# Start-up of the mixer: small loads moved to the sync queue, coefficients turned in two steps, rotary and decay preparation moved later

A Trainium2 kernel in raw Bass, reviewed for correctness before it was run.

## The reference

~~~python
import jax, jax.numpy as jnp
from jax import lax
import numpy as np
D_MODEL = 2048
BATCH = 1
SEQ = 256
DEPTH = 1
HEAD_DIM = 128
N_MLSTM_HEADS = D_MODEL // 2 // HEAD_DIM
N_RET_HEADS = D_MODEL // 2 // HEAD_DIM
D_MLSTM = N_MLSTM_HEADS * HEAD_DIM
D_RET = N_RET_HEADS * HEAD_DIM
D_MIX = D_MLSTM + D_RET
D_PROJ = 4 * D_MLSTM + 2 * N_MLSTM_HEADS + 4 * D_RET
CHUNK = 128
CONV_WIDTH = 4
ROPE_BASE = 10000.0
D_FF = -(-(8 * D_MODEL) // (3 * 256)) * 256
NORM_EPS = 1e-6
kernel_name = "hybrid_mlstm_retention_sandwich_block"
SPLITS = list(np.cumsum([D_MLSTM, D_MLSTM, D_MLSTM, D_MLSTM, N_MLSTM_HEADS, N_MLSTM_HEADS, D_RET, D_RET, D_RET]))
def rmsnorm(x, g):
    xf = x.astype(jnp.float32)
    y = xf * lax.rsqrt(jnp.mean(xf * xf, axis=-1, keepdims=True) + NORM_EPS)
    return (y * g.astype(jnp.float32)).astype(x.dtype)
def head_rmsnorm(h, g):
    B, S, H, D = h.shape
    y = h * lax.rsqrt(jnp.mean(h * h, axis=-1, keepdims=True) + NORM_EPS)
    return y.reshape(B, S, H * D) * g.astype(jnp.float32)
def causal_dwconv(u, w, b):
    C = u.shape[-1]
    out = lax.conv_general_dilated(u, w.astype(u.dtype)[:, None, :], window_strides=(1,),
                                   padding=[(CONV_WIDTH - 1, 0)],
                                   dimension_numbers=("NWC", "WIO", "NWC"),
                                   feature_group_count=C)
    return out + b.astype(u.dtype)
def split_heads(t, H):
    B, S, _ = t.shape
    return t.reshape(B, S, H, HEAD_DIM)
def rotary(t, positions):
    D = t.shape[-1]
    inv_freq = ROPE_BASE ** (-jnp.arange(0, D, 2, dtype=jnp.float32) / D)
    ang = positions.astype(jnp.float32)[..., None] * inv_freq
    cos, sin = jnp.cos(ang)[:, :, None, :], jnp.sin(ang)[:, :, None, :]
    t1, t2 = t[..., : D // 2], t[..., D // 2:]
    return jnp.concatenate([t1 * cos - t2 * sin, t2 * cos + t1 * sin], axis=-1)
def to_chunks(t):
    B, S, H, D = t.shape
    return t.reshape(B, S // CHUNK, CHUNK, H, D).transpose(0, 3, 1, 2, 4)
def gate_chunks(t):
    B, S, H = t.shape
    return t.reshape(B, S // CHUNK, CHUNK, H).transpose(0, 3, 1, 2)
def from_chunks(t):
    B, H, NC, L, D = t.shape
    return t.transpose(0, 2, 3, 1, 4).reshape(B, NC * L, H, D)
def mlstm_chunkwise(q, k, v, i_pre, f_pre):
    B, S, H, D = q.shape
    q, k, v = to_chunks(q), to_chunks(k) * (D ** -0.5), to_chunks(v)
    ig = gate_chunks(i_pre)
    b = jnp.cumsum(gate_chunks(jax.nn.log_sigmoid(f_pre)), axis=-1)
    b_last = b[..., -1]
    w_end = b_last[..., None] - b + ig
    def step(carry, inp):
        C, n, m = carry
        kc, vc, wc, bl = inp
        m_new = jnp.maximum(bl + m, wc.max(-1))
        decay = jnp.exp(bl + m - m_new)
        a = jnp.exp(wc - m_new[..., None])[..., None] * kc
        C_new = decay[..., None, None] * C + jnp.einsum("bhld,bhle->bhde", a, vc)
        n_new = decay[..., None] * n + a.sum(axis=2)
        return (C_new, n_new, m_new), (C, n, m)
    init = (jnp.zeros((B, H, D, D), jnp.float32), jnp.zeros((B, H, D), jnp.float32),
            jnp.zeros((B, H), jnp.float32))
    xs = (jnp.moveaxis(k, 2, 0), jnp.moveaxis(v, 2, 0), jnp.moveaxis(w_end, 2, 0), jnp.moveaxis(b_last, 2, 0))
    _, (C0, n0, m0) = lax.scan(step, init, xs)
    C0 = jnp.moveaxis(C0, 0, 2)
    n0 = jnp.moveaxis(n0, 0, 2)
    m0 = jnp.moveaxis(m0, 0, 2)
    causal = jnp.tril(jnp.ones((CHUNK, CHUNK), dtype=bool))
    log_d = jnp.where(causal, b[..., :, None] - b[..., None, :] + ig[..., None, :], -jnp.inf)
    log_inter = b + m0[..., None]
    m_row = jnp.maximum(log_inter, log_d.max(-1))
    dmat = jnp.exp(log_d - m_row[..., None])
    inter_scale = jnp.exp(log_inter - m_row)
    s = jnp.einsum("bhcld,bhcsd->bhcls", q, k) * dmat
    num = inter_scale[..., None] * jnp.einsum("bhcld,bhcde->bhcle", q, C0) + jnp.einsum("bhcls,bhcse->bhcle", s, v)
    den = inter_scale * jnp.einsum("bhcld,bhcd->bhcl", q, n0) + s.sum(-1)
    h = num / jnp.maximum(jnp.abs(den), jnp.exp(-m_row))[..., None]
    return from_chunks(h)
def retention_chunkwise(q, k, v):
    B, S, H, D = q.shape
    log_gamma = jnp.log(1.0 - jnp.exp2(-5.0 - jnp.arange(H, dtype=jnp.float32)))
    q, k, v = to_chunks(q), to_chunks(k) * (D ** -0.5), to_chunks(v)
    idx = jnp.arange(CHUNK, dtype=jnp.float32)
    rel = idx[:, None] - idx[None, :]
    decay_mask = jnp.where(rel >= 0, jnp.exp(log_gamma[:, None, None] * jnp.maximum(rel, 0.0)), 0.0)
    scores = jnp.einsum("bhcld,bhcsd->bhcls", q, k) * decay_mask[None, :, None]
    o_intra = jnp.einsum("bhcls,bhcse->bhcle", scores, v)
    key_decay = jnp.exp(log_gamma[:, None] * (CHUNK - 1 - idx))
    U = jnp.einsum("bhcld,bhcle->bhcde", k * key_decay[None, :, None, :, None], v)
    chunk_decay = jnp.exp(log_gamma * CHUNK)[None, :, None, None]
    def step(R, u):
        return chunk_decay * R + u, R
    _, R0 = lax.scan(step, jnp.zeros((B, H, D, D), jnp.float32), jnp.moveaxis(U, 2, 0))
    R0 = jnp.moveaxis(R0, 0, 2)
    query_decay = jnp.exp(log_gamma[:, None] * (idx + 1.0))
    o_inter = jnp.einsum("bhcld,bhcde->bhcle", q * query_decay[None, :, None, :, None], R0)
    return from_chunks(o_intra + o_inter)
def setup_inputs(seed: int = 0) -> dict:
    key = jax.random.key(seed)
    ks = jax.random.split(key, 20)
    f32 = jnp.float32
    def nrm(k, shape, scale):
        return jax.random.normal(k, shape, f32) * scale
    def gain(k, shape):
        return 1.0 + 0.02 * jax.random.normal(k, shape, f32)
    x = jax.random.normal(ks[0], (BATCH, SEQ, D_MODEL), f32)
    start = jax.random.randint(ks[1], (BATCH, 1), 0, 1024, dtype=jnp.int32)
    positions = (start + jnp.arange(SEQ, dtype=jnp.int32)[None, :]).astype(jnp.int32)
    b_fgate = jnp.linspace(3.0, 6.0, N_MLSTM_HEADS, dtype=f32)[None, :] + nrm(ks[7], (DEPTH, N_MLSTM_HEADS), 0.01)
    return {
        "x": x,
        "positions": positions,
        "g_mix_pre": gain(ks[2], (DEPTH, D_MODEL)),
        "w_in": nrm(ks[3], (DEPTH, D_MODEL, D_PROJ), D_MODEL ** -0.5),
        "conv_w": nrm(ks[4], (DEPTH, CONV_WIDTH, 2 * D_MLSTM), CONV_WIDTH ** -0.5),
        "conv_b": nrm(ks[5], (DEPTH, 2 * D_MLSTM), 0.02),
        "b_igate": nrm(ks[6], (DEPTH, N_MLSTM_HEADS), 0.1),
        "b_fgate": b_fgate,
        "g_mlstm_head": gain(ks[8], (DEPTH, D_MLSTM)),
        "g_ret_head": gain(ks[9], (DEPTH, D_RET)),
        "w_out": nrm(ks[10], (DEPTH, D_MIX, D_MODEL), D_MIX ** -0.5),
        "g_mix_post": gain(ks[11], (DEPTH, D_MODEL)),
        "g_ffn_pre": gain(ks[12], (DEPTH, D_MODEL)),
        "w_gate": nrm(ks[13], (DEPTH, D_MODEL, D_FF), D_MODEL ** -0.5),
        "w_up": nrm(ks[14], (DEPTH, D_MODEL, D_FF), D_MODEL ** -0.5),
        "w_down": nrm(ks[15], (DEPTH, D_FF, D_MODEL), D_FF ** -0.5),
        "g_ffn_post": gain(ks[16], (DEPTH, D_MODEL)),
    }
def reference(x, positions, g_mix_pre, w_in, conv_w, conv_b, b_igate, b_fgate, g_mlstm_head, g_ret_head,
              w_out, g_mix_post, g_ffn_pre, w_gate, w_up, w_down, g_ffn_post):
    f32 = jnp.float32
    for l in range(DEPTH):
        h = rmsnorm(x, g_mix_pre[l])
        proj = h @ w_in[l]
        mq, mk, mv, mo, mi, mf, rq, rk, rv, rg = jnp.split(proj, SPLITS, axis=-1)
        qk = jax.nn.silu(causal_dwconv(jnp.concatenate([mq, mk], axis=-1), conv_w[l], conv_b[l]))
        mq, mk = qk[..., :D_MLSTM], qk[..., D_MLSTM:]
        hm = mlstm_chunkwise(split_heads(mq, N_MLSTM_HEADS).astype(f32),
                             split_heads(mk, N_MLSTM_HEADS).astype(f32),
                             split_heads(mv, N_MLSTM_HEADS).astype(f32),
                             (mi + b_igate[l]).astype(f32), (mf + b_fgate[l]).astype(f32))
        hm = head_rmsnorm(hm, g_mlstm_head[l]) * jax.nn.sigmoid(mo.astype(f32))
        rq_h = rotary(split_heads(rq, N_RET_HEADS).astype(f32), positions)
        rk_h = rotary(split_heads(rk, N_RET_HEADS).astype(f32), positions)
        hr = retention_chunkwise(rq_h, rk_h, split_heads(rv, N_RET_HEADS).astype(f32))
        hr = head_rmsnorm(hr, g_ret_head[l]) * jax.nn.silu(rg.astype(f32))
        mix = jnp.concatenate([hm, hr], axis=-1).astype(x.dtype) @ w_out[l]
        x = x + rmsnorm(mix, g_mix_post[l])
        h = rmsnorm(x, g_ffn_pre[l])
        ff = (jax.nn.silu(h @ w_gate[l]) * (h @ w_up[l])) @ w_down[l]
        x = x + rmsnorm(ff, g_ffn_post[l])
    return x
_drawn_inputs = setup_inputs
def setup_inputs(seed=0):
    import zlib
    import numpy as np
    out = dict(_drawn_inputs(seed))
    spreads = {}
    factors = {'conv_b': 2.695,
     'b_igate': 148.377,
     'g_mlstm_head': 57.431,
     'g_ret_head': 48.551,
     'g_mix_post': 3.541,
     'g_ffn_pre': 3.496,
     'g_ffn_post': 53.543}
    for name, (base, spread) in spreads.items():
        noise = np.random.default_rng([zlib.crc32(name.encode()), seed]).standard_normal(out[name].shape)
        drawn = base * np.exp(spread * noise) if base else spread * noise
        out[name] = __import__('jax').numpy.asarray(drawn.astype(out[name].dtype))
    for name, factor in factors.items():
        out[name] = (out[name] * factor).astype(out[name].dtype)
    return out
~~~

## The kernel before

This version passed the check below.

Parts that the change does not touch are left out, as marked.

~~~python
import math
from contextlib import ExitStack
import numpy as np
import concourse.bass as bass
from concourse import mybir
ALU = mybir.AluOpType
ACT = mybir.ActivationFunctionType
F32 = mybir.dt.float32
F32R = mybir.dt.float32r
I32 = mybir.dt.int32
P = 128
SEQ = 256
D = 2048
HD = 128
HEADS = 8
DH = HEADS * HD
D_FF = 5632
KT = D // P
KF = D_FF // P
TT = SEQ // P
CONV = 4
EPS = 1e-6
SCALE = HD ** -0.5
COL_RET = 4 * DH + 2 * HEADS
SUB = 1024
RAW_CHUNKS = 4
AHEAD = 4
R_V = 0
R_IN = R_V + 4
R_OUT = R_IN + 12
R_FF = R_OUT + 4
PAIRS = D_FF // 256
R_DOWN = R_FF + PAIRS
DOWN_SUBS = KF // 2
N_SUBS = 8 * R_DOWN + 4 * DOWN_SUBS
SPLIT_OUT = 2
E_IN = 2
E_OUT = E_IN + 24
E_FF = E_OUT + 4
E_DOWN = E_FF + 2 * PAIRS
C_GPRE, C_GFFN, C_CONVB, C_GHEAD, C_CONVW = 0, 16, 32, 48, 64
# ... lines 42 to 44 left out
ROUND = 1.5 * 2.0 ** 23
LOG_GAMMA = [math.log(1.0 - 2.0 ** (-5.0 - h)) for h in range(HEADS)]
S_SQ, S_VAR, S_SD, S_RSTD = 0, 2, 4, 6
S_PSQ, S_PSUM, S_PVAR, S_PSD, S_PRSTD = 8, 16, 18, 20, 22
S_SPARE = 24
S_HEAD, S_HEAD_COLS = 32, 16
H_DEN, H_RECIP, H_SQ, H_VAR, H_SD, H_RSTD, H_SCALE = range(0, 14, 2)
# ... lines 52 to 57 left out
def later_tiles(s):
    return range(s + 7, s + 9) if s % 2 and s < 8 else ()
def head_at(rnd, s, first):
    for group in range(4):
        n, odd = divmod(8 * (rnd - gate_round(group)) + s - first, 2)
        if not odd and 0 <= n < 4:
            return 4 * group + n
    return None
def unit_at(rnd, s, lag):
    rnd, s = rnd - (lag > s), (s - lag) % 8
    if R_IN <= rnd < R_OUT and s % 4 == 3:
        return (*divmod(rnd - R_IN, 3), s // 4)
    return None
def hybrid_layer(nc, x, positions, g_mix_pre, w_in, conv_w, conv_b, b_igate, b_fgate, g_mlstm_head,
                 g_ret_head, w_out, g_mix_post, g_ffn_pre, w_gate, w_up, w_down, g_ffn_post,
                 inv_freq, out):
    with ExitStack() as ctx:
        def sb(name, shape, dt=F32, stack=ctx):
            return stack.enter_context(nc.sbuf_tensor(name, shape, dt))
        def sem(name):
            return ctx.enter_context(nc.semaphore(name))
        raw = sb("raw", [P, RAW_CHUNKS, 2 * SUB])
        w_hi = sb("w_hi", [P, AHEAD, SUB], F32R)
        w_lo = sb("w_lo", [P, AHEAD, SUB], F32R)
        resid = sb("resid", [P, TT, D])
        columns = sb("columns", [P, 2, P])
        ident, coef = columns[:, 0, :], columns[:, 1, :]
        rms_row = columns[:].rearrange("p a c -> p (a c)")
        right = sb("right", [P, 2, SEQ])
        stat = sb("stat", [P, S_HEAD + 2 * S_HEAD_COLS])
        mixer = ExitStack()
        late = ExitStack()
        mixed = sb("mixed", [P, TT, D], stack=late)
        g_post1 = sb("g_post1", [P, D], stack=late)
        late.close()
        decay = sb("decay", [P, 2 * HEADS, 3 * P], stack=mixer)
        v_sb = sb("v_sb", [P, TT, 2 * HEADS, HD + 1], stack=mixer)
        hT = sb("hT", [P, KT, 2 * SEQ], F32R, stack=mixer)
        start = ExitStack()
        h0 = sb("h0", [P, TT, D], stack=start)
        sel = sb("sel", [HEADS, HEADS, P], stack=start)
        sel_r = sb("sel_r", [HEADS, HEADS, P], F32R, stack=start)
        neg_m = sb("neg_m", [HEADS, 2, SEQ], F32R, stack=start)
        rel = sb("rel", [P, 3 * P], stack=start)
        wg = sb("wg", [P, KT, 2 * HEADS], stack=start)
        wg_both = sb("wg_both", [P, KT, P], F32R, stack=start)
        start.close()
        mixT = sb("mixT", [P, KT, 2 * SEQ], F32R, stack=mixer)
        qT = sb("qT", [P, 4, SEQ], stack=mixer)
        kT = sb("kT", [P, 4, SEQ], stack=mixer)
        gT = sb("gT", [P, 4, SEQ], stack=mixer)
        probs = sb("probs", [P, 3 * P], stack=mixer)
        y = sb("y", [P, 2, TT, HD], stack=mixer)
        pre = sb("pre", [P, 2, SEQ + CONV - 1], stack=mixer)
        cosT = sb("cosT", [P, SEQ], stack=mixer)
        sinT = sb("sinT", [P, SEQ], stack=mixer)
        a_col = sb("a_col", [P, TT, HEADS], stack=mixer)
        floor = sb("floor", [P, TT, 2 * HEADS], stack=mixer)
        vec = sb("vec", [P, 4], stack=mixer)
        mixer.close()
        new = pre[:, :, CONV - 1:]
        spin = gT[:, 0:2, :]
# ... lines 120 to 124 left out
        last.close()
        h2T = sb("h2T", [P, KT, 2 * SEQ], F32R, stack=ffn)
        ff_g = sb("ff_g", [P, 2, SEQ], stack=ffn)
        ff_u = sb("ff_u", [P, 2, SEQ], stack=ffn)
        ctx.callback(ffn.close)
        def row(n):
            return h0[:, n // 8, (n % 8) * SEQ:(n % 8 + 1) * SEQ]
        def gate_halves(c0):
            return wg_both[:, :, c0:c0 + 64].rearrange("p k (a c) -> p k a c", c=32)[:, :, :, 0:HEADS]
        R_RIGHT, R_Z, R_ABS, R_EXP, R_LN, R_A, R_F, R_M, R_NEGM, R_NEGROW, R_ONES,\
            R_LEFT_LO, R_RIGHT_LO = range(13)
        bank = ctx.enter_context(nc.psum_tensor("bank", [P, 8, 512], F32))
        B_S, B_PV, B_T = 4, 5, 7
        B_GATES, B_COEF = 3, 2
        def turned_bank(k, first):
            return 4 + k // 2 % 4 if first else k // 2
        def acc(pair):
            return bank[:, 2 * pair:2 * pair + 2, :]
        def spread(h):
            return bank[:, 4 + h // 2, (h % 2) * SEQ:(h % 2 + 1) * SEQ]
        def pv_out(a):
            return bank[:, B_PV + a % 2, 0:TT * (HD + 1)].rearrange("p (t c) -> p t c", t=TT)
        raw_full = [sem(f"raw_full{n}") for n in range(RAW_CHUNKS)]
        hi_done = sem("hi_done")
        lo_done = sem("lo_done")
        sub_done = sem("sub_done")
        acc_free = sem("acc_free")
        right_ready = sem("right_ready")
        x_in = [sem(f"x_in{t}") for t in range(TT)]
        small_in = sem("small_in")
        wg_in = sem("wg_in")
        post_in = sem("post_in")
        zeroed = sem("zeroed")
        consts = sem("consts")
        dve_step = sem("dve_step")
        sq_done = sem("sq_done")
        var_ready = sem("var_ready")
        sd_ready = sem("sd_ready")
        resid_ready = sem("resid_ready")
        h_ready = sem("h_ready")
        xT_done = sem("xT_done")
        xT_hi = sem("xT_hi")
        xT_lo = sem("xT_lo")
        coef_T = sem("coef_T")
        coef_ready = sem("coef_ready")
        wg_rounded = sem("wg_rounded")
        wg_ready = sem("wg_ready")
# ... lines 172 to 192 left out
        yT_done = sem("yT_done")
        mix_ready = sem("mix_ready")
        mix_hi = sem("mix_hi")
        mix_lo = sem("mix_lo")
        gate_normed = sem("gate_normed")
        silu_done = sem("silu_done")
        gate_scaled = sem("gate_scaled")
        rms_spread = sem("rms_spread")
        ff_ready = sem("ff_ready")
        ff_hi = sem("ff_hi")
        ff_lo = sem("ff_lo")
        stored = sem("stored")
        SMALL = 16 * 10
        CONSTS = 9
        V_HEADS = TT
        V_POST1 = V_HEADS + 2 * HEADS + 1
        V_NORM2 = V_POST1 + TT
        V_POST2 = V_NORM2 + 1
        Q_HEADS = TT
        Q_POST1 = Q_HEADS + TT * 2 * HEADS
        Q_NORM2 = Q_POST1 + 4 * TT
        Q_POST2 = Q_NORM2 + TT
        CHUNKS = 4
        OUT_PARTS = 4
        def pair_of(group, part, u):
            return 4 * group + 2 * part + u
        block = ctx.enter_context(nc.Block())
        @block.sync
        def _(sp):
            def load(rnd, q, src, wait=True):
                if wait:
                    sp.wait_ge(lo_done, 8 * (rnd - 1) + 2 * q + 2)
                k = src.shape[1]
                sp.dma_start(raw[:, q, :].rearrange("p (k c) -> p k c", k=k), src)\
                  .then_inc(raw_full[q], 16)
            def rows(w, k0, n, col, width):
                return w[k0 * P:(k0 + n) * P, bass.ds(col, width)].rearrange("(k p) c -> p k c", p=P)
            for t in range(TT):
                sp.dma_start(resid[:, t, :], x[0, t * P:(t + 1) * P, :]).then_inc(x_in[t], 16)
            for r in range(4):
                for q in range(4):
                    load(r, q, rows(w_in, 8 * (r % 2) + 2 * q, 2, 2 * DH + (r // 2) * COL_RET, 1024),
                         wait=r > 0)
                if r == 1:
                    sp.dma_start(wg[:], rows(w_in, 0, KT, 4 * DH, 2 * HEADS)).then_inc(wg_in, 16)
            with sp.Fori(0, 2) as kind:
                with sp.Fori(0, 2) as half:
                    for n, part in enumerate((0, 1, 3)):
                        for q in range(4):
                            col = COL_RET * kind + 512 * half + (part * DH + (q // 2) * 256)
                            load(6 * kind + 3 * half + (R_IN + n), q,
                                 rows(w_in, 8 * (q % 2), 8, col, 256))
            with sp.Fori(0, 4) as g:
                for q in range(4):
                    load(g + R_OUT, q, rows(w_out, 4 * q, 4, 512 * g, 512))
            with sp.Fori(0, PAIRS) as i:
                for q in range(4):
                    load(i + R_FF, q, rows(w_gate if q < 2 else w_up, 8 * (q % 2), 8, 256 * i, 256))
            for n in range(4 * KF // 4):
                g, k = divmod(n, KF // 4)
                load(R_DOWN + n // 4, n % 4, rows(w_down, 4 * k, 4, 512 * g, 512))
            for t in range(TT):
                for c in range(OUT_PARTS):
                    sp.wait_ge(resid_ready, TT * CHUNKS + OUT_PARTS * t + c + 1)
                    cols = slice(c * D // OUT_PARTS, (c + 1) * D // OUT_PARTS)
                    sp.dma_start(out[0, t * P:(t + 1) * P, cols], resid[:, t, cols]).then_inc(stored, 16)
            sp.wait_ge(stored, 16 * TT * OUT_PARTS)
        @block.gpsimd
        def _(pool):
            pool.memset(ident, 0.0).then_inc(zeroed, 1)
            pool.memset(sel[:], 0.0).then_inc(zeroed, 1)
            pool.iota(rel[:, 0:2 * P], [[1, 2 * P]], base=0, channel_multiplier=-1,
                      allow_small_or_imprecise_dtypes=True).then_inc(zeroed, 1)
            pool.iota(rel[:, 2 * P:3 * P], [[1, P]], base=0, channel_multiplier=-1,
                      allow_small_or_imprecise_dtypes=True).then_inc(zeroed, 1)
            pool.wait_ge(zeroed, 4)
            pool.affine_select(ident, ident, [[-1, P]], ALU.not_equal, 1.0, base=0,
                               channel_multiplier=1).then_inc(consts, 1)
            pool.affine_select(sel[:], sel[:], [[-1, HEADS], [0, P]], ALU.not_equal, 1.0, base=0,
# ... lines 272 to 283 left out
                    block_ = decay[:, h, c * P:(c + 1) * P]
                    ins = pool.affine_select(block_, block_, [[1, P]], ALU.is_ge, 0.0, base=0,
                                             channel_multiplier=-1)
                ins.then_inc(masked, 1)
            pool.wait_ge(probs_ready, 2 * HEADS)
            pool.dma_start(g_post1[:], g_mix_post[0:1, :].partition_broadcast(P)).then_inc(post_in, 16)
            pool.wait_ge(sub_done, 8 * R_DOWN)
            pool.dma_start(g_post2[:], g_ffn_post[0:1, :].partition_broadcast(P)).then_inc(post_in, 16)
        @block.scalar
        def _(act):
            def square_root_table():
                act.activation(stat[:, S_SPARE + 1:S_SPARE + 2], stat[:, S_SPARE:S_SPARE + 1], ACT.Sqrt)
            def hi(rnd, s):
                rnd, s = rnd + s // 8, s % 8
                act.wait_ge(raw_full[s // 2], 16 * (rnd + 1))
                act.activation(w_hi[:, s % AHEAD, :], raw[:, s // 2, (s % 2) * SUB:(s % 2 + 1) * SUB],
                               ACT.Copy).then_inc(hi_done, 1)
            def ahead(rnd, s):
                act.wait_ge(sub_done, 8 * rnd + s + 1)
                hi(rnd, s + AHEAD)
            def root(dst, src, count):
                act.wait_ge(var_ready, count)
                act.activation(dst, src, ACT.Sqrt).then_inc(sd_ready, 1)
            def transposed_hi(dst, gain, banks0, tiles=range(KT), first=False):
                for k in tiles:
                    act.wait_ge(xT_done, banks0 + k // 2 + 1)
                    act.activation(dst[:, k, 0:SEQ],
                                   bank[:, turned_bank(k, first), (k % 2) * SEQ:(k % 2 + 1) * SEQ],
                                   ACT.Copy, scale=coef[:, gain + k:gain + k + 1]).then_inc(xT_hi, 1)
            for src, r0, n in ((g_mix_pre, C_GPRE, 16), (g_ffn_pre, C_GFFN, 16),
                               (conv_b, C_CONVB, 16), (g_mlstm_head, C_GHEAD, 8),
                               (g_ret_head, C_GHEAD + 8, 8)):
                act.dma_start(right[r0:r0 + n, 0, 0:P], src[0, :].rearrange("(r c) -> r c", c=P))\
                  .then_inc(small_in, 16)
            act.dma_start(right[C_CONVW:C_CONVW + 64, 0, 0:P],
                         conv_w[0].rearrange("j (r c) -> (j r) c", c=P)).then_inc(small_in, 16)
            act.dma_start(vec[0:HEADS, 2:3], b_igate[0, :].rearrange("(h o) -> h o", o=1))\
              .then_inc(small_in, 16)
            act.dma_start(vec[32:32 + HEADS, 2:3], b_fgate[0, :].rearrange("(h o) -> h o", o=1))\
              .then_inc(small_in, 16)
            act.dma_start(vec[:, 0:1], inv_freq).then_inc(small_in, 16)
            act.dma_start(cosT[:].bitcast(I32), positions[0:1, :].partition_broadcast(P))\
              .then_inc(small_in, 16)
            act.wait_ge(acc_free, 2)
            square_root_table()
            for t in range(TT):
                act.wait_ge(x_in[t], 16)
                act.activation(h0[:, t, :], resid[:, t, :], ACT.Square,
                               accum_out=stat[:, S_SQ + t:S_SQ + t + 1]).then_inc(sq_done, 1)
                root(stat[:, S_SD + t:S_SD + t + 1], stat[:, S_VAR + t:S_VAR + t + 1], t + 1)
            act.wait_ge(coef_ready, 1)
            for s in range(AHEAD):
                transposed_hi(hT, C_GPRE, 0, start_tiles(s), True)
                hi(0, s)
            transposed_hi(hT, C_GPRE, 0, start_tiles(AHEAD), True)
            def v_round(r, first=False):
                for s in range(8):
                    ahead(r, s)
                    if first:
                        transposed_hi(hT, C_GPRE, 0, later_tiles(s), True)
                    if first and s == 7:
                        act.activation(sel_r[:], sel[:], ACT.Copy)
                    if first and s in (4, 6):
                        n = s // 2 - 2
                        act.wait_ge(angles, n + 1)
                        act.activation((sinT, cosT)[n][:], row(2 + n), ACT.Sin,
                                       scale=1.0 if n else vec[:, 1:2]).then_inc(rope_ready, 1)
                    if first and s >= 6:
                        act.wait_ge(consts, CONSTS)
                        for h in range(4 * s - 24, 4 * s - 20):
                            act.activation(decay[:, HEADS + h, :], rel[:], ACT.Exp, scale=LOG_GAMMA[h])\
                               .then_inc(decay_ready, 1)
            v_round(0, first=True)
            v_round(1)
            v_round(2)
            act.wait_ge(wg_in, 16)
            act.wait_ge(consts, CONSTS)
            act.activation(gate_halves(0), wg[:].rearrange("p k (a c) -> p k a c", a=2), ACT.Copy)\
               .then_inc(wg_rounded, 1)
            v_round(3)
            def mlstm_decay(h):
                if h == 0:
                    act.wait_ge(cols_ready, 1)
                    act.activation(floor[:, :, 0:HEADS], floor[:, :, 0:HEADS], ACT.Exp)
                if h % 2 == 0:
                    act.wait_ge(spread_done, h + 2)
                act.activation(decay[:, h, 0:SEQ], spread(h), ACT.Exp, bias=a_col[:, 0, h:h + 1])
                act.activation(decay[:, h, SEQ:3 * P], spread(h)[:, P:2 * P], ACT.Exp,
                               bias=a_col[:, 1, h:h + 1]).then_inc(decay_ready, 1)
            def copy_right(pair, event):
                act.wait_ge(acc_free, event + 2)
                act.activation(right[:], acc(pair)[:, :, SEQ:2 * SEQ], ACT.Copy)\
                   .then_inc(right_ready, 1)
            def head_col(a, c):
# ... lines 378 to 380 left out
            def head_step(rnd, s):
                a = head_at(rnd, s, 4)
                if a is not None:
                    root(head_stat(a, H_SD), head_stat(a, H_VAR), V_HEADS + a + 1)
                a = head_at(rnd, s, 3)
                if a is not None:
                    act.wait_ge(recip_ready, a + 1)
                    for t in range(TT):
# ... lines 389 to 394 left out
                a = head_at(rnd, s, 2)
                if a is not None:
                    act.wait_ge(pv_done, a + 1)
                    act.activation(head_stat(a, H_DEN), pv_out(a)[:, :, HD], ACT.Abs).then_inc(den_ready, 1)
                a = head_at(rnd, s, 7)
                if a is not None:
                    act.wait_ge(mix_ready, a + 1)
                    act.activation(mixT[:, a, 0:SEQ], gT[:, a % 4, :], ACT.Copy).then_inc(mix_hi, 1)
            def mixer_step(rnd, s):
# ... lines 404 to 406 left out
                ended = unit_at(rnd, s, 1)
                if ended and ended[1] == 2:
                    group, part, u = ended
                    two = slice(2 * u, 2 * u + 2)
# ... lines 411 to 414 left out
                if ended and ended[1] < 2:
                    group, part, u = ended
                    act.wait_ge(tiles_done, pair_of(group, part, u) + 1)
                    act.activation((qT, kT)[part][:, 2 * u:2 * u + 2, :], new,
                                   ACT.Silu if group < 2 else ACT.Copy).then_inc(pair_ready, 1)
            def gate_rows():
                act.wait_ge(gates_full, 1)
# ... lines 422 to 473 left out
            for c in range(CHUNKS):
                transposed_hi(h2T, C_GFFN, KT // 2, range(4 * c, 4 * c + 4))
            def ffn_pair(i, first=False):
                for s in range(8):
                    ahead(i + R_FF, s)
# ... lines 479 to 498 left out
            for g in range(4):
                full, end = divmod(DOWN_SUBS * (g + 1) - 1, 8)
                with act.Fori(3 * g, full) as r:
                    for s in range(8):
                        ahead(r + R_DOWN, s)
                for s in range(8 if g < 3 else 8 - AHEAD):
                    ahead(R_DOWN + full, s)
                    if s == end:
# ... lines 507 to 511 left out
        def _(dve):
# ... lines 513 to 517 left out
            def lo(rnd, s):
                rnd, s = rnd + s // 8, s % 8
                dve.wait_ge(hi_done, 8 * rnd + s + 1)
                dve.tensor_tensor(w_lo[:, s % AHEAD, :], raw[:, s // 2, (s % 2) * SUB:(s % 2 + 1) * SUB],
                                  w_hi[:, s % AHEAD, :].bitcast(F32), ALU.subtract).then_inc(lo_done, 1)
            def transposed_lo(dst, gain, tiles0, tiles=range(KT), first=False):
                for k in tiles:
                    dve.wait_ge(xT_hi, tiles0 + 2 * (k // 2) + 2)
                    dve.scalar_tensor_tensor(
                        dst[:, k, SEQ:2 * SEQ],
                        bank[:, turned_bank(k, first), (k % 2) * SEQ:(k % 2 + 1) * SEQ],
                        coef[:, gain + k:gain + k + 1], dst[:, k, 0:SEQ].bitcast(F32),
                        ALU.mult, ALU.subtract).then_inc(xT_lo, 1)
            dve.memset(vec[0:64, 1:2], 1.0)
            dve.memset(vec[64:128, 1:2], -1.0)
            dve.memset(stat[:, S_SPARE:S_SPARE + 1], 0.0).then_inc(acc_free, 2)
            dve.memset(stat[:, S_SPARE + 2:S_SPARE + 3], 0.0).then_inc(y_ready, 2)
            for t in range(TT):
                dve.wait_ge(sq_done, t + 1)
                dve.tensor_scalar(stat[:, S_VAR + t:S_VAR + t + 1], stat[:, S_SQ + t:S_SQ + t + 1],
                                  1.0 / D, EPS, ALU.mult, ALU.add).then_inc(var_ready, 1)
                dve.wait_ge(sd_ready, t + 1)
                link(dve.reciprocal(stat[:, S_RSTD + t:S_RSTD + t + 1], stat[:, S_SD + t:S_SD + t + 1]))
                for c in range(CHUNKS):
                    cols = slice(512 * c, 512 * (c + 1))
                    dve.tensor_scalar(h0[:, t, cols], resid[:, t, cols],
                                      stat[:, S_RSTD + t:S_RSTD + t + 1], None, ALU.mult)\
                       .then_inc(h_ready, 1)
                if t == 0:
                    dve.wait_ge(coef_T, 1)
                    dve.tensor_copy(coef, bank[:, B_COEF, 0:P]).then_inc(coef_ready, 1)
            dve.wait_ge(coef_ready, 1)
            for s in range(AHEAD):
                transposed_lo(hT, C_GPRE, 0, start_tiles(s), True)
                lo(0, s)
            transposed_lo(hT, C_GPRE, 0, start_tiles(AHEAD), True)
            pos, ang, turns = row(0), row(1), row(4)
            def angle(dst, quarter):
                link(dve.tensor_scalar(turns, ang, 1.0 / (2 * math.pi), quarter, ALU.mult, ALU.add))
                link(dve.tensor_scalar(turns, turns, ROUND, None, ALU.add))
                link(dve.tensor_scalar(turns, turns, ROUND, quarter, ALU.subtract, ALU.subtract))
                link(dve.scalar_tensor_tensor(dst, turns, -TWO_PI_1, ang, ALU.mult, ALU.add))
                link(dve.scalar_tensor_tensor(dst, turns, -TWO_PI_2, dst, ALU.mult, ALU.add))
                link(dve.scalar_tensor_tensor(dst, turns, -TWO_PI_3, dst, ALU.mult, ALU.add))
                dve.tensor_scalar(dst, dst, -3.1415925, 3.1415925, ALU.max, ALU.min).then_inc(angles, 1)
            def v_half(e):
                for s in range(16):
                    lo(2 * e, s + AHEAD)
                    if e == 0:
                        transposed_lo(hT, C_GPRE, 0, later_tiles(s), True)
                    if e == 0 and s == 2:
                        dve.wait_ge(small_in, SMALL)
                        link(dve.tensor_copy(pos, cosT[:].bitcast(I32)))
                        link(dve.tensor_scalar(ang, pos, vec[:, 0:1], None, ALU.mult))
                        angle(row(2), 0.0)
                    if e == 0 and s == 4:
                        angle(row(3), 0.25)
                    if e == 1 and s == 9:
                        dve.wait_ge(wg_rounded, 1)
                        dve.tensor_tensor(gate_halves(64), wg[:].rearrange("p k (a c) -> p k a c", a=2),
                                          gate_halves(0).bitcast(F32), ALU.subtract)\
                           .then_inc(wg_ready, 1)
                dve.wait_ge(sub_done, 16 * e + 16)
                for c in range(2):
                    for t in range(TT):
                        ins = dve.tensor_copy(v_sb[:, t, 8 * e + 4 * c:8 * e + 4 * c + 4, 0:HD],
                                              acc(2 * e + c)[:, t, :].rearrange("p (h c) -> p h c", c=HD))
                    ins.then_inc(v_out if e else acc_free, 1)
            v_half(0)
            v_half(1)
            def gates(ins, n):
                ins.then_inc(gates_dve, 1)
                dve.wait_ge(gates_dve, n)
            def rowi(n):
                return row(n)[0:HEADS]
            def rowf(n):
                return row(n)[32:32 + HEADS]
            dve.wait_ge(rope_ready, 2)
            dve.wait_ge(gates_act, 1)
            for n, p0 in enumerate((0, 32)):
                z = row(R_Z)[p0:p0 + HEADS]
                link(dve.scalar_tensor_tensor(z, row(R_LEFT_LO)[p0:p0 + HEADS], 1.0,
                                              row(R_RIGHT_LO)[p0:p0 + HEADS], ALU.mult, ALU.add))
                link(dve.tensor_tensor(z, z, row(R_RIGHT)[p0:p0 + HEADS], ALU.add))
                gates(dve.scalar_tensor_tensor(z, bank[p0:p0 + HEADS, B_GATES, 0:SEQ],
                                               vec[p0:p0 + HEADS, 2:3], z, ALU.add, ALU.add), n + 1)
            gates(dve.scalar_tensor_tensor(rowf(R_ABS), rowf(R_Z), -1.0, rowf(R_Z), ALU.mult, ALU.max), 3)
            link(dve.memset(rowf(R_ONES), 1.0))
# ... lines 606 to 624 left out
            def unit_sums(rnd, u, part):
                event = event_of(rnd, u)
                dve.wait_ge(right_ready, event - E_IN + 1)
                summed = gT[:, 2 * u:2 * u + 2, :] if part == 2 else new
                dve.tensor_tensor(summed, acc(u)[:, :, 0:SEQ], right[:], ALU.add).then_inc(acc_free, 1)
                dve.wait_ge(acc_free, event + 3)
            def signalled(ins):
# ... lines 632 to 663 left out
            def weigh(a):
                dve.wait_ge(scores_done, a + 1)
                dve.wait_ge(*((masked, a + 1) if a < HEADS else (decay_ready, HEADS)))
                if a >= 1:
                    dve.wait_ge(pv_done, a)
# ... lines 669 to 738 left out
            def last_columns(dst, gain, squares0, t, sd_count):
# ... lines 740 to 748 left out
                link(dve.reciprocal(stat[:, S_PRSTD + t:S_PRSTD + t + 1],
                                    stat[:, S_PSD + t:S_PSD + t + 1]))
            def add_result(src, t, c0, c1):
                dve.scalar_tensor_tensor(resid[:, t, c0:c1], src[:, t, c0:c1],
                                         stat[:, S_PRSTD + t:S_PRSTD + t + 1], resid[:, t, c0:c1],
# ... lines 754 to 790 left out
            def token_norms_b():
                dve.wait_ge(rms_spread, 1)
                link(dve.tensor_copy(rms_row, bank[:, B_S, 0:SEQ]))
            def ffn_pair(i, first=False):
                for s in range(8):
                    lo(i + R_FF, s + AHEAD)
# ... lines 797 to 842 left out
        def _(pe):
            def mm(out_, lhsT, rhs, start, stop):
                return pe.matmul(out_, lhsT, rhs, start=start, stop=stop, skip_group_check=True)
            def transposed(src, t, b, first=False):
                for k in range(2):
                    ins = pe.transpose(bank[:, turned_bank(2 * b, first),
# ... lines 849 to 852 left out
            def sub_columns(rnd, s, act_T, pair):
                pe.wait_ge(lo_done, 8 * rnd + s + 1)
                slot, quarter = s % AHEAD, s % 4
                for c in range(2):
                    for j in range(4):
# ... lines 858 to 860 left out
                        ins = mm(bank[:, 2 * pair + c, 0:SEQ], w_lo[:, slot, cols], act_T[:, k, 0:SEQ],
                                 False, k == KT - 1)
                ins.then_inc(sub_done, 1)
            def unit_columns(rnd, unit, event, act_T, before=None, after=None):
# ... lines 865 to 872 left out
            def sub_tokens(count, slot, act_T, pair, k0, last, tiles=range(TT)):
                pe.wait_ge(lo_done, count)
                for j in range(2):
                    k, w = k0 + j, slice(512 * j, 512 * (j + 1))
                    for t in tiles:
                        hi_x = act_T[:, k, t * P:(t + 1) * P]
                        lo_x = act_T[:, k, SEQ + t * P:SEQ + (t + 1) * P]
                        mm(bank[:, 2 * pair + t, :], hi_x, w_hi[:, slot, w], k == 0, False)
                        mm(bank[:, 2 * pair + t, :], hi_x, w_lo[:, slot, w], False, False)
                        ins = mm(bank[:, 2 * pair + t, :], lo_x, w_hi[:, slot, w], False, k == last)
                if TT - 1 in tiles:
                    ins.then_inc(sub_done, 1)
# ... lines 885 to 892 left out
            def keep_clock(products, b):
                for _ in range(products):
                    mm(bank[:, b, 0:P], ident, ident, True, True)
            def sub_value(e, k):
                pe.wait_ge(lo_done, 16 * e + k + 1)
                slot = k % AHEAD
                for t in range(TT):
                    hi_x = hT[:, k, t * P:(t + 1) * P]
                    lo_x = hT[:, k, SEQ + t * P:SEQ + (t + 1) * P]
                    for c in range(2):
                        o, w = acc(2 * e + c)[:, t, :], slice(512 * c, 512 * (c + 1))
                        mm(o, hi_x, w_hi[:, slot, w], k == 0, False)
                        mm(o, hi_x, w_lo[:, slot, w], False, False)
                        ins = mm(o, lo_x, w_hi[:, slot, w], False, k == KT - 1)
                ins.then_inc(sub_done, 1)
            pe.wait_ge(consts, 1)
            keep_clock(17, 1)
            pe.wait_ge(small_in, SMALL)
            pe.transpose(bank[:, B_COEF, 0:P], right[:, 0, 0:P], ident).then_inc(coef_T, 1)
            def start_transposed(t, c):
                pe.wait_ge(h_ready, CHUNKS * t + c + 1)
                for b in (2 * c, 2 * c + 1):
                    transposed(h0, t, b, True)
            for c in range(2):
                start_transposed(0, c)
            keep_clock(4, 1)
            for c in range(2):
                start_transposed(1, c)
            keep_clock(6, 1)
            pe.wait_ge(coef_ready, 1)
            pe.wait_ge(acc_free, 2)
            for k in range(KT):
                pe.wait_ge(xT_lo, k + 1)
                sub_value(0, k)
                if k % 2 and k < 8:
                    pe.wait_ge(h_ready, CHUNKS * TT)
                    pe.wait_ge(xT_lo, k + 1)
                    for t in range(TT):
                        transposed(h0, t, 4 + k // 2, True)
            for k in range(KT):
                sub_value(1, k)
            pe.wait_ge(acc_free, E_IN + 2)
            pe.wait_ge(wg_ready, 1)
            for k in range(KT):
                ins = mm(bank[0:104, B_GATES, :], wg_both[:, k, 0:104], hT[:, k, :], k == 0, k == KT - 1)
            ins.then_inc(gates_full, 1)
            def gate_columns():
                pe.wait_ge(v_out, 2)
                pe.wait_ge(gates_dve, 11)
                for n, r in enumerate((R_A, R_NEGROW)):
                    for t in range(TT):
                        c = (TT * n + t) * HEADS
                        ins = pe.transpose(bank[:, 4, c:c + HEADS], row(r)[0:HEADS, t * P:(t + 1) * P],
                                           ident[0:HEADS, 0:HEADS])
                ins.then_inc(cols_T, 1)
            def spread_rows():
                pe.wait_ge(consts, CONSTS)
                pe.wait_ge(cols_ready, 1)
                for h in range(HEADS):
                    mm(spread(h), sel_r[:, h, :], neg_m[:, 0, :], True, False)
                    mm(spread(h), sel_r[:, h, :], neg_m[:, 1, :], False, True).then_inc(spread_done, 1)
            def scores(group, n):
                pe.wait_ge(decay_ready, 2 * HEADS)
                pe.wait_ge(pair_ready, 4 * group + (3 + n // 2))
                mm(bank[:, B_S, 0:SEQ], kT[:, n, 0:P], qT[:, n, :], True, True)
                mm(bank[:, B_S, SEQ:SEQ + P], kT[:, n, P:2 * P], qT[:, n, P:2 * P], True, True)\
                    .then_inc(scores_done, 1)
            def weighted(group, n):
                pe.wait_ge(probs_ready, 4 * group + (n + 1))
                pe.wait_ge(y_ready, 4 * group + (n + 1))
                o = bank[:, B_PV + n % 2, :]
                v = v_sb[:, :, bass.ds(4 * group + n, 1), :].rearrange("p t o c -> p t (o c)")
                mm(o[:, 0:HD + 1], probs[:, 0:P], v[:, 0, :], True, True)
                mm(o[:, HD + 1:2 * (HD + 1)], probs[:, P:2 * P], v[:, 0, :], False, False)
                mm(o[:, HD + 1:2 * (HD + 1)], probs[:, 2 * P:3 * P], v[:, 1, :], False, True)\
                    .then_inc(pv_done, 1)
            def turned(group, n):
# ... lines 970 to 972 left out
                for t in range(TT):
                    ins = pe.transpose(bank[:, B_T, t * P:(t + 1) * P], y[:, n % 2, t, :], ident)
                ins.then_inc(yT_done, 1)
            def gate_units(group, rnd, event):
# ... lines 977 to 1018 left out
            def first_pair(s):
                if s < 4:
                    pe.wait_ge(xT_lo, KT + 4 * (s + 1))
            def first_pair_after(s):
                if s < 2:
# ... lines 1024 to 1046 left out
_INS = ["x", "positions", "g_mix_pre", "w_in", "conv_w", "conv_b", "b_igate", "b_fgate",
        "g_mlstm_head", "g_ret_head", "w_out", "g_mix_post", "g_ffn_pre", "w_gate", "w_up", "w_down",
        "g_ffn_post"]
def kernel(**inputs):
# ... lines 1051 to 1057 left out
    for name in _INS + ["inv_freq"]:
# ... lines 1059 to 1062 left out
        args.append(nc.dram_tensor(f"in_{name}", a.shape, mybir.dt.from_np(a.dtype),
                                   kind="ExternalInput").ap())
    out = nc.dram_tensor("out_0", (1, SEQ, D), F32, kind="ExternalOutput").ap()
# ... lines 1066 to 1069 left out
~~~

## The change

The change shortens the path to the first matmul. Only `g_mix_pre` and the first 128 rows of the value weights are needed at once, so each gets its own load and semaphore (`gain_in`, `raw_first`). The other small inputs go on the sync queue behind the first weight round. The gain is transposed alone into bank 2, and the remaining coefficients are transposed into bank 7 midway through the first value projection. The rotary angles, the sines and the retention decay move about one round later, off the crowded start.

~~~diff
--- before.py
+++ after.py
@@ -91,8 +91,9 @@
         g_post1 = sb("g_post1", [P, D], stack=late)
         late.close()
         decay = sb("decay", [P, 2 * HEADS, 3 * P], stack=mixer)
         v_sb = sb("v_sb", [P, TT, 2 * HEADS, HD + 1], stack=mixer)
+        sb("phase", [P, 96], stack=mixer)
         hT = sb("hT", [P, KT, 2 * SEQ], F32R, stack=mixer)
         start = ExitStack()
         h0 = sb("h0", [P, TT, D], stack=start)
         sel = sb("sel", [HEADS, HEADS, P], stack=start)
@@ -134,9 +135,9 @@
         R_RIGHT, R_Z, R_ABS, R_EXP, R_LN, R_A, R_F, R_M, R_NEGM, R_NEGROW, R_ONES,\
             R_LEFT_LO, R_RIGHT_LO = range(13)
         bank = ctx.enter_context(nc.psum_tensor("bank", [P, 8, 512], F32))
         B_S, B_PV, B_T = 4, 5, 7
-        B_GATES, B_COEF = 3, 2
+        B_GATES, B_GAIN, B_COEF = 3, 2, 7
         def turned_bank(k, first):
             return 4 + k // 2 % 4 if first else k // 2
         def acc(pair):
             return bank[:, 2 * pair:2 * pair + 2, :]
@@ -151,8 +152,10 @@
         acc_free = sem("acc_free")
         right_ready = sem("right_ready")
         x_in = [sem(f"x_in{t}") for t in range(TT)]
         small_in = sem("small_in")
+        gain_in = sem("gain_in")
+        raw_first = sem("raw_first")
         wg_in = sem("wg_in")
         post_in = sem("post_in")
         zeroed = sem("zeroed")
         consts = sem("consts")
@@ -201,9 +204,9 @@
         ff_ready = sem("ff_ready")
         ff_hi = sem("ff_hi")
         ff_lo = sem("ff_lo")
         stored = sem("stored")
-        SMALL = 16 * 10
+        SMALL = 16 * 9
         CONSTS = 9
         V_HEADS = TT
         V_POST1 = V_HEADS + 2 * HEADS + 1
         V_NORM2 = V_POST1 + TT
@@ -228,12 +231,31 @@
             def rows(w, k0, n, col, width):
                 return w[k0 * P:(k0 + n) * P, bass.ds(col, width)].rearrange("(k p) c -> p k c", p=P)
             for t in range(TT):
                 sp.dma_start(resid[:, t, :], x[0, t * P:(t + 1) * P, :]).then_inc(x_in[t], 16)
+            sp.dma_start(right[C_GPRE:C_GPRE + 16, 0, 0:P], g_mix_pre[0, :].rearrange("(r c) -> r c", c=P))\
+              .then_inc(gain_in, 16)
+            sp.dma_start(raw[:, 0, 0:SUB], w_in[0:P, bass.ds(2 * DH, SUB)]).then_inc(raw_first, 16)
+            sp.dma_start(raw[:, 0, SUB:2 * SUB], w_in[P:2 * P, bass.ds(2 * DH, SUB)]).then_inc(raw_full[0], 16)
             for r in range(4):
-                for q in range(4):
+                for q in range(1 if r == 0 else 0, 4):
                     load(r, q, rows(w_in, 8 * (r % 2) + 2 * q, 2, 2 * DH + (r // 2) * COL_RET, 1024),
                          wait=r > 0)
+                if r == 0:
+                    for src, r0, n in ((g_ffn_pre, C_GFFN, 16),
+                               (conv_b, C_CONVB, 16), (g_mlstm_head, C_GHEAD, 8),
+                               (g_ret_head, C_GHEAD + 8, 8)):
+                        sp.dma_start(right[r0:r0 + n, 0, 0:P], src[0, :].rearrange("(r c) -> r c", c=P))\
+                          .then_inc(small_in, 16)
+                    sp.dma_start(right[C_CONVW:C_CONVW + 64, 0, 0:P],
+                                 conv_w[0].rearrange("j (r c) -> (j r) c", c=P)).then_inc(small_in, 16)
+                    sp.dma_start(vec[0:HEADS, 2:3], b_igate[0, :].rearrange("(h o) -> h o", o=1))\
+                      .then_inc(small_in, 16)
+                    sp.dma_start(vec[32:32 + HEADS, 2:3], b_fgate[0, :].rearrange("(h o) -> h o", o=1))\
+                      .then_inc(small_in, 16)
+                    sp.dma_start(vec[:, 0:1], inv_freq).then_inc(small_in, 16)
+                    sp.dma_start(cosT[:].bitcast(I32), positions[0:1, :].partition_broadcast(P))\
+                      .then_inc(small_in, 16)
                 if r == 1:
                     sp.dma_start(wg[:], rows(w_in, 0, KT, 4 * DH, 2 * HEADS)).then_inc(wg_in, 16)
             with sp.Fori(0, 2) as kind:
                 with sp.Fori(0, 2) as half:
@@ -292,11 +314,14 @@
         @block.scalar
         def _(act):
             def square_root_table():
                 act.activation(stat[:, S_SPARE + 1:S_SPARE + 2], stat[:, S_SPARE:S_SPARE + 1], ACT.Sqrt)
-            def hi(rnd, s):
+            def hi(rnd, s, first=False):
+                if first:
+                    act.wait_ge(raw_first, 16)
                 rnd, s = rnd + s // 8, s % 8
-                act.wait_ge(raw_full[s // 2], 16 * (rnd + 1))
+                if not first:
+                    act.wait_ge(raw_full[s // 2], 16 * (rnd + 1))
                 act.activation(w_hi[:, s % AHEAD, :], raw[:, s // 2, (s % 2) * SUB:(s % 2 + 1) * SUB],
                                ACT.Copy).then_inc(hi_done, 1)
             def ahead(rnd, s):
                 act.wait_ge(sub_done, 8 * rnd + s + 1)
@@ -309,22 +334,8 @@
                     act.wait_ge(xT_done, banks0 + k // 2 + 1)
                     act.activation(dst[:, k, 0:SEQ],
                                    bank[:, turned_bank(k, first), (k % 2) * SEQ:(k % 2 + 1) * SEQ],
                                    ACT.Copy, scale=coef[:, gain + k:gain + k + 1]).then_inc(xT_hi, 1)
-            for src, r0, n in ((g_mix_pre, C_GPRE, 16), (g_ffn_pre, C_GFFN, 16),
-                               (conv_b, C_CONVB, 16), (g_mlstm_head, C_GHEAD, 8),
-                               (g_ret_head, C_GHEAD + 8, 8)):
-                act.dma_start(right[r0:r0 + n, 0, 0:P], src[0, :].rearrange("(r c) -> r c", c=P))\
-                  .then_inc(small_in, 16)
-            act.dma_start(right[C_CONVW:C_CONVW + 64, 0, 0:P],
-                         conv_w[0].rearrange("j (r c) -> (j r) c", c=P)).then_inc(small_in, 16)
-            act.dma_start(vec[0:HEADS, 2:3], b_igate[0, :].rearrange("(h o) -> h o", o=1))\
-              .then_inc(small_in, 16)
-            act.dma_start(vec[32:32 + HEADS, 2:3], b_fgate[0, :].rearrange("(h o) -> h o", o=1))\
-              .then_inc(small_in, 16)
-            act.dma_start(vec[:, 0:1], inv_freq).then_inc(small_in, 16)
-            act.dma_start(cosT[:].bitcast(I32), positions[0:1, :].partition_broadcast(P))\
-              .then_inc(small_in, 16)
             act.wait_ge(acc_free, 2)
             square_root_table()
             for t in range(TT):
                 act.wait_ge(x_in[t], 16)
@@ -333,30 +344,31 @@
                 root(stat[:, S_SD + t:S_SD + t + 1], stat[:, S_VAR + t:S_VAR + t + 1], t + 1)
             act.wait_ge(coef_ready, 1)
             for s in range(AHEAD):
                 transposed_hi(hT, C_GPRE, 0, start_tiles(s), True)
-                hi(0, s)
+                hi(0, s, first=s == 0)
             transposed_hi(hT, C_GPRE, 0, start_tiles(AHEAD), True)
-            def v_round(r, first=False):
+            def v_round(r):
                 for s in range(8):
                     ahead(r, s)
-                    if first:
+                    if r == 0:
                         transposed_hi(hT, C_GPRE, 0, later_tiles(s), True)
-                    if first and s == 7:
+                    if r == 1 and s == 7:
                         act.activation(sel_r[:], sel[:], ACT.Copy)
-                    if first and s in (4, 6):
+                    if r == 1 and s in (4, 6):
                         n = s // 2 - 2
                         act.wait_ge(angles, n + 1)
                         act.activation((sinT, cosT)[n][:], row(2 + n), ACT.Sin,
                                        scale=1.0 if n else vec[:, 1:2]).then_inc(rope_ready, 1)
-                    if first and s >= 6:
+                    if r == 1 and s >= 6:
                         act.wait_ge(consts, CONSTS)
                         for h in range(4 * s - 24, 4 * s - 20):
                             act.activation(decay[:, HEADS + h, :], rel[:], ACT.Exp, scale=LOG_GAMMA[h])\
                                .then_inc(decay_ready, 1)
-            v_round(0, first=True)
+            v_round(0)
             v_round(1)
             v_round(2)
+            act.wait_ge(coef_ready, 2)
             act.wait_ge(wg_in, 16)
             act.wait_ge(consts, CONSTS)
             act.activation(gate_halves(0), wg[:].rearrange("p k (a c) -> p k a c", a=2), ACT.Copy)\
                .then_inc(wg_rounded, 1)
@@ -544,9 +556,9 @@
                                       stat[:, S_RSTD + t:S_RSTD + t + 1], None, ALU.mult)\
                        .then_inc(h_ready, 1)
                 if t == 0:
                     dve.wait_ge(coef_T, 1)
-                    dve.tensor_copy(coef, bank[:, B_COEF, 0:P]).then_inc(coef_ready, 1)
+                    dve.tensor_copy(coef[:, C_GPRE:C_GPRE + KT], bank[:, B_GAIN, 0:KT]).then_inc(coef_ready, 1)
             dve.wait_ge(coef_ready, 1)
             for s in range(AHEAD):
                 transposed_lo(hT, C_GPRE, 0, start_tiles(s), True)
                 lo(0, s)
@@ -564,14 +576,17 @@
                 for s in range(16):
                     lo(2 * e, s + AHEAD)
                     if e == 0:
                         transposed_lo(hT, C_GPRE, 0, later_tiles(s), True)
-                    if e == 0 and s == 2:
+                    if e == 0 and s == 12:
+                        dve.wait_ge(coef_T, 2)
+                        dve.tensor_copy(coef[:, C_GFFN:P], bank[:, B_COEF, C_GFFN:P]).then_inc(coef_ready, 1)
+                    if e == 0 and s == 10:
                         dve.wait_ge(small_in, SMALL)
                         link(dve.tensor_copy(pos, cosT[:].bitcast(I32)))
                         link(dve.tensor_scalar(ang, pos, vec[:, 0:1], None, ALU.mult))
                         angle(row(2), 0.0)
-                    if e == 0 and s == 4:
+                    if e == 0 and s == 13:
                         angle(row(3), 0.25)
                     if e == 1 and s == 9:
                         dve.wait_ge(wg_rounded, 1)
                         dve.tensor_tensor(gate_halves(64), wg[:].rearrange("p k (a c) -> p k a c", a=2),
@@ -583,8 +598,9 @@
                         ins = dve.tensor_copy(v_sb[:, t, 8 * e + 4 * c:8 * e + 4 * c + 4, 0:HD],
                                               acc(2 * e + c)[:, t, :].rearrange("p (h c) -> p h c", c=HD))
                     ins.then_inc(v_out if e else acc_free, 1)
             v_half(0)
+            dve.wait_ge(coef_ready, 2)
             v_half(1)
             def gates(ins, n):
                 ins.then_inc(gates_dve, 1)
                 dve.wait_ge(gates_dve, n)
@@ -906,10 +922,11 @@
                         ins = mm(o, lo_x, w_hi[:, slot, w], False, k == KT - 1)
                 ins.then_inc(sub_done, 1)
             pe.wait_ge(consts, 1)
             keep_clock(17, 1)
-            pe.wait_ge(small_in, SMALL)
-            pe.transpose(bank[:, B_COEF, 0:P], right[:, 0, 0:P], ident).then_inc(coef_T, 1)
+            pe.wait_ge(gain_in, 16)
+            pe.transpose(bank[:, B_GAIN, 0:KT], right[C_GPRE:C_GPRE + KT, 0, 0:P], ident[0:KT, 0:KT])\
+              .then_inc(coef_T, 1)
             def start_transposed(t, c):
                 pe.wait_ge(h_ready, CHUNKS * t + c + 1)
                 for b in (2 * c, 2 * c + 1):
                     transposed(h0, t, b, True)
@@ -928,8 +945,12 @@
                     pe.wait_ge(h_ready, CHUNKS * TT)
                     pe.wait_ge(xT_lo, k + 1)
                     for t in range(TT):
                         transposed(h0, t, 4 + k // 2, True)
+                if k == 11:
+                    pe.wait_ge(small_in, SMALL)
+                    pe.transpose(bank[:, B_COEF, 0:P], right[:, 0, 0:P], ident).then_inc(coef_T, 1)
+            pe.wait_ge(coef_ready, 2)
             for k in range(KT):
                 sub_value(1, k)
             pe.wait_ge(acc_free, E_IN + 2)
             pe.wait_ge(wg_ready, 1)
~~~

## The check

The check is the build for the chip, then a run in the instruction-level simulator with its race detector on. The run must end, and the outputs must be finite and agree with the reference within bounds. The ways it can end:

A. it passes
B. a data race: two accesses to the same memory (SBUF, PSUM or DRAM) that nothing orders, a PSUM bank conflict among them
C. a semaphore race: a wait that different increments can meet, or an increment or clear that is not ordered with a wait and can change what the wait sees
D. deadlock or hang: instructions wait on each other for ever, whether the build finds the cycle, the simulator stops, or the run times out
E. NaN or inf turns up in an output or on the way
F. wrong values: finite, but they differ from the reference by more than the check allows
G. a read of memory that was never written or still holds another tile's data, or an access out of bounds
H. the build refuses the kernel: no space, an operand or instruction that the hardware rules do not allow, or a check of the builder such as low-precision accumulation
I. the chip stops the program with an error

## The review, before the run

**Bank 7, the new `B_COEF` (least trusted).** With `first=True`, `turned_bank` gives `4 + k // 2 % 4`, so bank 7 holds tiles 6 and 7, then tiles 14 and 15. PE writes tiles 14 and 15 after `sub_value(0, 7)`, through `transposed(h0, t, 4 + k // 2, True)`. Tile 14 occupies columns 0:256. The new `pe.transpose(bank[:, B_COEF, 0:P], ...)` at `k == 11` overwrites columns 0:128 of that tile.

The readers of tiles 14 and 15 are ACT and DVE at `later_tiles(7)`.
- ACT runs `ahead(0, 7)`, which is `hi(0, 11)` and raises `hi_done` to 12. Only then does it read bank 7 in `transposed_hi`.
- DVE at s = 7 runs `lo(0, 11)`, which raises `lo_done` to 12. Only then does it run `transposed_lo` on tiles 14 and 15, raising `xT_lo` to 15 and 16.

By the transpose at k = 11, PE has waited for `xT_lo` >= 12 (`pe.wait_ge(xT_lo, k + 1)`), `lo_done` >= 12 and `small_in`. `xT_lo` = 12 comes from tiles 10 and 11 at s = 3. `lo_done` = 12 comes just before the tile 14 and 15 reads. `h_ready` and `small_in` say nothing about these reads. So nothing orders the PE write after the ACT and DVE reads of the same bytes.

At k = 12, `lo_done` >= 13 would follow `transposed_lo(15)` in DVE order. A wait for `xT_lo` >= 16 would also close it. Neither is present.

In time the reads probably finish first. `hi(0, 11)` waits for `sub_done` >= 8 and `raw_full[1]` >= 32, and PE still has sub 11 to do after it. The values may therefore be right, but a detector that follows semaphore order should object. The Trainium skill's PSUM page also treats two engines in one bank and quadrant at once as a hardware collision.

**Bank 7 afterwards.** DVE copies it after `dve.wait_ge(coef_T, 2)`. PE waits for `coef_ready` >= 2 before `sub_value(1, ...)` writes banks 4 to 7. Safe.

**Bank 2, `B_GAIN`.** The transpose is 16x128 to 128x16 with `ident[0:KT, 0:KT]`. DVE copies it, and PE waits for `coef_ready` >= 1 before acc(1) is written. Safe.

**`coef`.** The second copy writes columns 16:128. Early readers use `C_GPRE + k`, below 16. ACT and DVE wait for `coef_ready` >= 2 before later users. Safe.

**`right`.** PE reads all rows after `gain_in` and `small_in`. ACT's `copy_right` overwrites it only after `coef_ready` >= 2, which follows that read. Safe.

**`raw` chunk 0.** `raw_first` reaches 16 for sub 0, and `raw_full[0]` reaches 16 for sub 1. Round 1 brings `raw_full[0]` to 32, as `16 * (rnd + 1)` requires. The reload waits for `lo_done` >= 2. Shapes and rows match the old two-tile load.

**`small_in`.** Four gains and biases, `conv_w`, two gate biases, `inv_freq` and positions make nine loads, so 144 = `16 * 9`. They are issued before any sync wait.

**Progress.** ACT waits for `angles` 1 at global step 12 and 2 at step 14. DVE gives them at s = 10 and s = 13, and each ACT `hi` precedes its wait. DVE's `coef_T` 2 at s = 12 needs only sub 11. No cycle found.

**`h0` rows, `cosT`, `sel_r`.** The rows are overwritten after sub 10, past the last `h0` transpose at k = 7. Positions are copied out of `cosT` before the Sin writes it. `sel_r` is still made before the gate rows.

**Space.** The visible tensors total about 212,456 bytes per partition with the 384-byte pad, against about 212,800 usable. Tight, but it fits. The pad shifts `hT` and everything after it in the mixer region together; reuse by FFN tensors comes long after.

**Numerics.** The arithmetic is unchanged.

A 0.14, B 0.77, C 0.02, D 0.02, E 0.01, F 0.02, G 0.01, H 0.01, I 0.00.

Forecast: B

## The result

The version failed with a data race.

~~~text
PsumBankConflict: PSUM bank conflict (core 0): PE WRITE(bank) and the earlier Activation READ(bank) both use PSUM bank 7, partitions 0-31, and nothing orders them: the earlier instruction is Activation instruction #33 and engine PE is only synchronized with Activation instructions through #31. Two engines may not access one 2048-byte PSUM bank within the same 32-partition quadrant at the same time, reads included and whether or not their bytes overlap (here partitions 0-127 on Activation and 0-127 on PE): the bank is one single-ported RAM per partition and the hardware does not arbitrate. On trn2 the NEFF runs to completion and NRT reports TRAINIUM_NC_ERROR_TYPE_PSUM_COLLISION (NRT_EXEC_COMPLETED_WITH_ERR, code 1004), a colliding read can return corrupted data and a colliding Activation or DVE write is mostly dropped; measured for every pairing of a PE write, an Activation read or write and a DVE read or write in one block, clean across quadrants and across banks. Order the two with a semaphore wait, or put them on different banks. (neuron-cc's scheduler fences such pairs, in a pass concourse does not run; Tile serializes the accesses to each PSUM bank.)
Prior Instruction I-537 : ACT Activation wait:S[xT_done]>=8 out=[dt.float32r@hT_set+7680:[[8192, 128], [1, 256]]] in=[dt.float32@bank_set+3840:[[4096, 128], [1, 256]], 0, dt.float32@columns_set+143:[[256, 128], [1, 1]], 0] func=ActivationFunctionType.Copy  update:S[xT_hi]++1
Current Instruction I-3578 :  PE Matmult wait:S[small_in]>=144 out=[dt.float32@bank_set+3584:[[4096, 128], [1, 128]]] in=[dt.float32@columns_set:[[256, 128], [1, 128]], dt.float32@right_set:[[512, 128], [1, 128]]] start_tensor_calc=True stop_tensor_calc=True is_transpose=True tile_size=(128, 128) tile_position=(0, 0)  update:S[coef_T]++1
~~~

## The repair

A later version passed the same check. Against the failing version:

~~~diff
--- before.py
+++ after.py
@@ -130,19 +130,19 @@
         ctx.callback(ffn.close)
         def row(n):
             return h0[:, n // 8, (n % 8) * SEQ:(n % 8 + 1) * SEQ]
         def gate_halves(c0):
             return wg_both[:, :, c0:c0 + 64].rearrange("p k (a c) -> p k a c", c=32)[:, :, :, 0:HEADS]
         R_RIGHT, R_Z, R_ABS, R_EXP, R_LN, R_A, R_F, R_M, R_NEGM, R_NEGROW, R_ONES,\
             R_LEFT_LO, R_RIGHT_LO = range(13)
         bank = ctx.enter_context(nc.psum_tensor("bank", [P, 8, 512], F32))
         B_S, B_PV, B_T = 4, 5, 7
-        B_GATES, B_GAIN, B_COEF = 3, 2, 7
+        B_GATES, B_GAIN, B_COEF = 3, 2, 4
         def turned_bank(k, first):
             return 4 + k // 2 % 4 if first else k // 2
         def acc(pair):
             return bank[:, 2 * pair:2 * pair + 2, :]
         def spread(h):
             return bank[:, 4 + h // 2, (h % 2) * SEQ:(h % 2 + 1) * SEQ]
         def pv_out(a):
             return bank[:, B_PV + a % 2, 0:TT * (HD + 1)].rearrange("p (t c) -> p t c", t=TT)
         raw_full = [sem(f"raw_full{n}") for n in range(RAW_CHUNKS)]
~~~

## Why

The fault is the new bank number in `B_GATES, B_GAIN, B_COEF = 3, 2, 7`, together with the place where the second coefficient transpose is issued. That transpose runs after `sub_value(0, 11)` under `if k == 11:`. Its only new wait is `pe.wait_ge(small_in, SMALL)`.

Bank 7 still belongs to the turned activations at that point. `turned_bank(k, True)` returns `4 + k // 2 % 4`, so tiles 14 and 15 land in bank 7. PE writes them after `sub_value(0, 7)`. ACT and DVE read them at `later_tiles(7)`, which is `range(14, 16)`.

The operands in the message fit this:
- The PE output starts at element 3584 = 7 × 512, bank 7, columns 0:128.
- The ACT input starts at 3840 = 3584 + 256, its output at 7680 = 15 × 512, and its scale at column 143 = 128 + 15. The output and the scale say tile 15; the input is the odd tile of bank 7, which fits.
- Its wait, `xT_done` >= 8, is `k // 2 + 1` for k = 15.

What PE knows at the transpose comes from `pe.wait_ge(xT_lo, k + 1)` and the wait in `sub_value`, both at 12:
- `xT_lo` 12 is reached by the DVE reads of tiles 10 and 11, and so implies ACT's reads through tile 11.
- `lo_done` 12 is raised by `lo(0, 11)`, which waited for `hi_done` 12, that is for ACT's `hi(0, 11)`.

On ACT, `hi(0, 11)` precedes the reads of tiles 14 and 15. Counting ACT activations from one gives 5 for the table load and the two squares and roots, 12 `hi` copies, and 14 tiles (0 to 13). That makes `hi(0, 11)` number 31, tile 14 number 32 and tile 15 number 33. The count takes the first eight tiles to come from `start_tiles`, whose body is left out. It matches the message: PE is synchronized through #31 and the conflict is with #33.

The two named accesses use different columns of bank 7. The rule goes by bank and quadrant, so that does not help. Tile 14 occupies columns 0:256, so the transpose also overwrites bytes that ACT and DVE read with no order against it. The message names neither that read nor the DVE reads.

The repair changes one constant, `B_COEF`, from 7 to 4. Bank 4 holds tiles 0 and 1, then 8 and 9. Those last reads happen at `later_tiles(1)`. DVE raises `xT_lo` to 10 after reading tile 9, and its own wait on `xT_hi` >= 10 covers ACT's reads. PE already holds `xT_lo` >= 12 at k = 11, so both readers are finished before the transpose starts.

The first value projection accumulates in banks 0 to 3, so bank 4 is not in use by it. The next writer of bank 4 is `sub_value(1, ...)`. It is held by `pe.wait_ge(coef_ready, 2)` until DVE has copied the coefficients. The repair therefore cures the fault by using a bank whose earlier reads are already ordered; it does not merely silence the check.

The rest of the change is kept and passes: the loads on the sync queue, `gain_in`, `raw_first`, the split copy into `coef`, the later angles and the `phase` pad. None of it needed altering. Keeping bank 7 and adding a PE wait for `xT_lo` >= 16 before the transpose should also order the accesses (not run).

The message does not settle whether the accesses overlapped in time, nor whether the outputs would have been right.

## On a chip

It can do harm: the Trainium skill's PSUM page says a TensorE write overlapping a ScalarE or VectorE access in the same bank and quadrant raises `PSUM_COLLISION` (status 1004) and mostly gives the reader wrong data. By the code, PE still runs the twelve matmuls of `sub_value(0, 11)` after `lo(0, 11)`, while ACT and DVE have only two tile reads each, so the accesses will probably miss each other. That is timing and not order, and no chip run is shown.

## The review in hindsight

The review named the fault and chose the right letter. The deciding step was to ask who last used bank 7 under `turned_bank`, and then to compare the values PE had waited for with the point at which those readers run: "`lo_done` = 12 comes just before the tile 14 and 15 reads." That is the gap in the message, which says PE is synchronized through ACT #31 while the read is #33.

It also separated likely timing from order: "The values may therefore be right, but a detector that follows semaphore order should object."

It dwelt on the overlap of tile 14's bytes, while the tool named tile 15 in other columns. The sentence on bank and quadrant collisions covers that case. It listed a wait for `xT_lo` >= 16 as a cure but did not look for a bank that was already free. Checking bank 4 against `xT_lo` >= 12 would have found the one-constant repair.

## What to carry to other kernels

When a change moves a PSUM result to another bank or to a later point, list the last readers and writers of that bank on every engine, and find the semaphore value the new writer has waited for that comes after those accesses. Check the bank's next users against the new result's reader in the same way. An increment made by the same engine just before its read proves nothing about the read. Count in whole banks and quadrants, since disjoint columns still collide. Look first for a bank whose earlier accesses are already covered by an existing wait, which may make a new wait unnecessary.
